# A change to a kernel

A Trainium2 kernel in raw Bass. Each change is traced through the code before it is run; then its result is given, and at the end why.

## The inputs

From the reference program:

~~~python
D_MODEL = 1024
BATCH = 1
SEQ = 512
DEPTH = 2
HEAD_DIM = 64
MLA_HEADS = 6
MLA_NOPE = 64
MLA_ROPE = 32
MLA_V = 64
MLA_Q_LORA = 256
MLA_KV_LORA = 128
NSA_HEADS = 6
NSA_KV_HEADS = 2
NSA_GROUP = NSA_HEADS // NSA_KV_HEADS
NSA_BRANCHES = 3
CMP_LEN = 32
CMP_STRIDE = 16
CMP_HIDDEN = 128
SEL_LEN = 64
SEL_TOPK = 16
WINDOW = 512
SB_HEADS = 4
D_MIX = MLA_HEADS * MLA_V + NSA_HEADS * HEAD_DIM + SB_HEADS * HEAD_DIM
D_FF = 2816
ROPE_THETA = 500000.0
PARTIAL_ROT = HEAD_DIM // 4
Q_BLOCK = 128
EPS = 1e-6
NEG_INF = -1e30
FORCE_SCORE = 1e4
NSA_KV_W = NSA_KV_HEADS * HEAD_DIM
IN_WIDTHS = (MLA_Q_LORA, MLA_KV_LORA, MLA_ROPE,
             NSA_HEADS * HEAD_DIM,
             NSA_KV_W, NSA_KV_W, NSA_KV_W, NSA_KV_W, NSA_KV_W, NSA_KV_W,
             NSA_HEADS * NSA_BRANCHES,
             SB_HEADS * HEAD_DIM, SB_HEADS * HEAD_DIM, SB_HEADS * HEAD_DIM)
D_IN = sum(IN_WIDTHS)
DEPTH_2 = 1
CHUNK = 128
GM_GROUPS = 8
GM_GROUP_DIM = 64
WINDOW_2 = 128
Q_HEADS = 8
def setup_inputs(seed=0):
    out = dict(first_inputs(seed))
    for name, value in second_inputs(seed + 1).items():
        if name != "x":
            out[name + "_2"] = value
    return out
def setup_inputs(seed=0):
    import zlib
    import numpy as np
    out = dict(_drawn_inputs(seed))
    spreads = {}
    factors = {'mla_q_norm': 5.514,
     'mla_kv_norm': 4.479,
     'nsa_gate_bias': 4.326,
     'nsa_cmp_pos_k': 8.0,
     'ffn2_norm': 2.926,
     'attn_norm_g_2': 3.288,
     'gm_v_norm_g_2': 6.896,
     'gm_b_spatial_2': 6.128,
     'attn_sinks_2': 61.112,
     'ffn_norm_g_2': 2.679,
     'router_group_b_2': 3.308,
     'router_expert_b_2': 32.913}
    for name, (base, spread) in spreads.items():
        noise = np.random.default_rng([zlib.crc32(name.encode()), seed]).standard_normal(out[name].shape)
        drawn = base * np.exp(spread * noise) if base else spread * noise
        out[name] = __import__('jax').numpy.asarray(drawn.astype(out[name].dtype))
    for name, factor in factors.items():
        out[name] = (out[name] * factor).astype(out[name].dtype)
    return out
~~~

## The kernel

This version passes the check below. Parts that the changes do not touch are left out, as marked.

~~~python
from contextlib import ExitStack
import numpy as np
import concourse.bass as bass
from concourse import mybir
ALU = mybir.AluOpType
ACT = mybir.ActivationFunctionType
AX = mybir.AxisListType
F32 = mybir.dt.float32
F32R = mybir.dt.float32r
P = 128
S = 512
D = 1024
# ... lines 13 to 15 left out
NEG = -1e30
DEPTH = 2
D_FF = 2816
FS = 256
GC = 0.7978845608028654
HD = 64
C_CQ, C_CKV, C_KR, C_NQ, C_KC, C_VC, C_KS, C_VS, C_KW, C_VW, C_G, C_SQ, C_SK, C_SV, C_END = (
    int(v) for v in np.cumsum([0, 256, 128, 32, 384, 128, 128, 128, 128, 128, 128, 18, 256, 256, 256]))
# ... lines 24 to 30 stand in the diff
    _CONST[_name] = (_CN, _CN + _n)
    _CN += _n
def constant_table():
    t = np.zeros((P, _CN), np.float32)
    def put(name, a):
        a = np.asarray(a, np.float32)
        t[:a.shape[0], _CONST[name][0]:_CONST[name][0] + a.shape[1]] = a
    r = np.arange(P)
    put("ident", np.eye(P))
    put("ones", np.ones((P, P)))
    put("negones", -np.ones((P, P)))
    put("negtri", -1.0 * (r[:, None] >= r[None, :]))
    put("causal", np.concatenate([np.zeros((P, 384)), np.where(r[None, :] <= r[:, None], 0.0, -NEG)], axis=1))
# ... lines 44 to 64 stand in the diff
    put("cmp_mask", np.where(np.arange(31)[None, None, :] * 16 + 31 <= q, 0.0, -NEG).reshape(P, -1))
    put("cmp_valid", (q[:, :, 0] >= 31))
    put("desc4", np.tile(4.0 - np.arange(4), (P, 1)))
    put("desc16", np.tile(16.0 - np.arange(16), (P, 1)))
# ... lines 69 to 77 left out
    rows = np.zeros((32, 384), np.float32)
# ... lines 79 to 84 left out
    put("iota", np.tile(np.arange(P), (P, 1)))
    put("window_row", np.tile(np.where(ok, 0.0, -NEG), (8, 1)))
    return t
MIX = (
    [("cq", 0, 0, "dve"), ("cq", 1, 0, "dve"), ("ckv", 0, 1, "dve"), ("kr", 0, 1, "dve")]
# ... lines 90 to 103 stand in the diff
HEADS = [("mla", h) for h in range(6)] + [("nsa", h) for h in NSA_ORDER]
SB_HEADS = 4
T_LIN = len(MIX)
# ... lines 107 to 109 left out
T_MIX = T_LIN + len(HEADS) + len(OUT_SEQ)
NSL = D_FF // FS
T_FF = NSL * KC
# ... lines 113 to 115 left out
TLF = TL - NHD
N_SPLIT = 10
LAST_TICKET = {}
# ... lines 119 to 138 stand in the diff
UNITS = []
for _kind, _h in HEADS:
    for _i in range(TB):
        br = ["mla"] if _kind == "mla" else ["cmp", "sel", "win"]
# ... lines 143 to 149 left out
XF = 512
# ... lines 151 to 159 left out
def build(nc, a, out):
    with ExitStack() as ctx:
        def sb(name, shape):
            return ctx.enter_context(nc.sbuf_tensor(name, shape, F32))
        def sem(name):
            return ctx.enter_context(nc.semaphore(name))
        const = sb("const", [P, _CN])
        def cst(name, rows=P, lo=0, hi=None):
            c0, c1 = _CONST[name]
            return const[0:rows, c0 + lo:(c1 if hi is None else c0 + hi)]
        ident = cst("ident")
# ... lines 171 to 176 left out
        slot = [sb(f"weights{s}", [P, 2048]) for s in range(3)]
# ... lines 178 to 180 left out
        et = sb("exp_tile", [P, 2, S])
        rt = sb("recip_tile", [P, S])
        place_of["lora"] = nc.sbuf_base
        lora = sb("lora", [P, 4, S])
# ... lines 185 to 187 left out
        arena = sb("arena", [P, 18000])
# ... lines 189 to 194 left out
        cmp_w2 = sb("cmp_w2", [P, 2, HD])
        hid_cmp = sb("hid_cmp", [P, 2, 62])
        cmp_t = sb("cmp_t", [P, 4, 62])
# ... lines 198 to 202 left out
        kcmp_T = sb("kcmp_T", [P, 2, 31])
# ... lines 204 to 225 left out
        off = [0]
        def view(*dims):
            n = int(np.prod(dims))
            v = arena[:, off[0]:off[0] + n]
            off[0] += n
            if len(dims) == 2:
                v = v.rearrange("p (a b) -> p a b", b=dims[1])
            return v
        q6 = view(6, S)
        k6 = view(6, S)
        mv = view(TB, 384)
        nq = view(3, S)
        nk = view(4, S)
        vsw = view(2 * TB, P)
        vs, vw = (vsw.rearrange("p (b t) d -> p b t d", t=2)[:, :, t, :] for t in range(2))
# ... lines 241 to 253 stand in the diff
        k2 = [view(S), rx[:, :, :, :].rearrange("p a b c -> p (a b c)")[:, 0:S]]
        v2 = view(TB, P)
        sig_a_at = off[0]
        sig_a = view(KC, S)
# ... lines 258 to 278 left out
        def split_at(name, shape, region, first=0):
# ... lines 280 to 329 left out
        acc = [ctx.enter_context(nc.psum_tensor(f"acc{i}", [P, S], F32)) for i in range(2)]
        score = [ctx.enter_context(nc.psum_tensor(f"score{i}", [P, S], F32)) for i in range(4)]
# ... lines 332 to 347 left out
        w_loaded = [sem(f"w_loaded{s}") for s in range(3)]
        small_loaded = sem("small_loaded")
        acc_full = sem("acc_full")
        acc_free = [sem(f"acc_free{i}") for i in range(2)]
# ... lines 352 to 368 left out
        lssq_full = sem("lssq_full")
        lrstd_ready = sem("lrstd_ready")
# ... lines 371 to 376 stand in the diff
        o_split = sem("o_split")
        out_hi_ready = sem("out_hi_ready")
        out_split = sem("out_split")
        gate_held = sem("gate_held")
        gelu_pre = sem("gelu_pre")
        gelu_exp = sem("gelu_exp")
# ... lines 383 to 463 left out
        def at(l, per_layer, n):
            return l * per_layer + n
        B1, BM, B2 = 0, T_FF, T_FF + T_MIX
# ... lines 467 to 470 left out
        def mix_full(l, n):
            return full_at(l, FM, n if n <= T_LIN else n - NHD)
# ... lines 473 to 484 left out
        w_uq, w_ukv = dmajor("mla_w_uq"), dmajor("mla_w_ukv")
# ... lines 486 to 494 left out
        def s3(s, c, n):
            return slot[s][:, 0:c * n].rearrange("p (c n) -> p c n", n=n)
# ... lines 497 to 520 left out
        def _(sp):
# ... lines 522 to 558 left out
            def ffn(l, ph):
                def load(s, sl, ap):
# ... lines 561 to 564 left out
                    sp.dma_start(s3(s, KC, FS) if s < 2 else s3(2, 2, D), ap).then_inc(w_loaded[s], 16)
# ... lines 566 to 573 left out
            def mix_loads(l):
                wi = w_in[l]
                def cols(s, c0, n, at_=0, w=256):
                    sp.dma_start(s3(s, KC, w)[:, :, at_:at_ + n], wi[:, :, c0:c0 + n]).then_inc(w_loaded[s], 16)
                for n in range(NLM):
# ... lines 579 to 581 left out
                    else:
                        if n - 3 < N_SPLIT:
                            sp.wait_ge(mix_w_split, at(l, N_SPLIT, n - 2))
                        else:
                            sp.wait_ge(acc_full, mix_full(l, LAST_TICKET[n - 3] + 1))
# ... lines 587 to 596 left out
                    elif n == 3:
                        for g in range(2):
                            cols(s, C_NQ + HD * (3 * g + 2), HD, at_=64 * g)
                        cols(s, C_KC, 128, at_=128)
# ... lines 601 to 610 stand in the diff
                        cols(s, C_VS, 128)
                        cols(s, C_VW, 128, at_=128)
                    elif n == 6:
                        cols(s, C_KW, 128, w=128)
                    elif n == 7:
                        cols(s, C_SQ, 256)
                    elif n == 8:
                        cols(s, C_SK, 256)
# ... lines 619 to 627 stand in the diff
                            sp.dma_start(s3(s, 16, P)[q * HD:(q + 1) * HD], w1[q]).then_inc(w_loaded[s], 16)
                    elif n != Q_LOAD:
                        j = P_LOAD.index(n)
                        oc = slice(j * 256, (j + 1) * 256)
                        sp.dma_start(s3(s, 6, 256)[:, 0:3, :], w_out[l][:, 0:3, oc]).then_inc(w_loaded[s], 16)
                        for g in range(2):
                            r0 = 384 + 192 * g
                            sp.dma_start(s3(s, 6, 256)[g * HD:(g + 1) * HD, 3:6, :],
                                         a["w_out"][l, r0:r0 + 192, oc].rearrange("(c p) f -> p c f", p=HD)
                                         ).then_inc(w_loaded[s], 16)
                    else:
                        sp.dma_start(s3(s, 2, D), w_out[l][:, 6:8, :]).then_inc(w_loaded[s], 16)
# ... lines 640 to 646 left out
            for n, (name, c0) in enumerate(SECOND):
# ... lines 648 to 653 left out
                else:
                    sp.wait_ge(acc_full, full_at(L, 0, LAST2[n - 3] + 1))
                if name == "q":
                    for c in range(2):
                        for g in range(2):
                            h = c0 // 128 + c + 4 * g
                            sp.dma_start(s3(s, KC, 256)[:, :, 128 * c + 64 * g:128 * c + 64 * g + 64],
                                         w_in2[:, :, 1024 + HD * h:1024 + HD * h + HD]).then_inc(w_loaded[s], 16)
# ... lines 662 to 670 left out
                else:
                    first = {"u": 0, "v": 512, "kv": 1536, "gate": 1792}[name]
# ... lines 673 to 715 left out
                sp.wait_ge(y_ready, b + 1)
                sp.dma_start(y_tok[:, b, :], y_got[:, 2 * b, :]).then_inc(y_stored, 16)
            sp.wait_ge(y_stored, 16 * TB)
# ... lines 719 to 728 stand in the diff
        for i in range(3):
            EVAC["nq", i] = (nq[:, i, :], -HD ** -0.5)
        for i in range(2):
            EVAC["sq", i] = (sq_T[:, i, :], HD ** -0.5)
# ... lines 733 to 743 stand in the diff
            eng.wait_ge(acc_free[n % 2], free_at(l, base, n + 2))
        def unit_info(n):
            kind, h, i, br, first, last = UNITS[n]
            blk = slice(i * P, (i + 1) * P)
# ... lines 748 to 767 left out
        def swa_info(n):
            h, i = SWA_UNITS[n]
            g, c = h // 4, h % 4
            lo = max(0, i - 1)
# ... lines 772 to 776 left out
        K_TILE = {"sel": (1, 0), "win": (2, 3)}
# ... lines 778 to 780 left out
        def _(pe):
# ... lines 782 to 798 left out
            def slices(l, ph):
                base, gub = (B1, B2)[ph], ph * 2 * NSL
                def half(sl, w):
# ... lines 802 to 806 left out
                    first = isinstance(sl, int) and sl + w == 0
                    hi, lo = [t[:, :].rearrange("p (c n) -> p c n", n=FS) for t in (w_hi[w], w_lo[w])]
# ... lines 809 to 830 left out
                def down(sl, par, last):
# ... lines 832 to 834 left out
                    hi, lo = [t[:, :].rearrange("p (c n) -> p c n", n=D) for t in (w_hi[tile], w_lo[tile])]
# ... lines 836 to 845 left out
            def linear(ps, s, width, col, m_cols, rhs, n_k, ready=None, chunk_ready=h_ready):
                for kc in range(n_k):
                    if ready is not None:
                        pe.wait_ge(chunk_ready, ready + kc + 1)
                    m = mm(ps[0:m_cols, :], s3(s, n_k, width)[:, kc, col:col + m_cols], rhs[:, kc, :],
                           start=kc == 0, stop=kc == n_k - 1)
                return m
# ... lines 853 to 877 left out
            def attend(l, per, u0, n_units, info, s_done, fr, fbase, head0):
# ... lines 879 to 906 left out
                for n in range(n_units + 1):
# ... lines 908 to 910 left out
                        turns(n)
                    if n >= 1:
# ... lines 913 to 929 stand in the diff
                    if ld is not None and ld < N_SPLIT:
                        pe.wait_ge(mix_w_split, at(l, N_SPLIT, ld + 1))
                    elif ld is not None:
                        s = ld % 3
                        slot_wait(s, l, NSL + sum(MIX_DMAS[s:ld + 1:3]))
# ... lines 935 to 942 left out
                    if (name, i) == ("kc", 0):
                        pe.wait_ge(rstd_T_ready, l + 1)
                        pe.wait_ge(lsq_ready, l + 1)
# ... lines 946 to 961 stand in the diff
                        m = linear_split(ps, ld, 256, 128 * i, 128, at(l, 3 * KC, KC) if n == 0 else None)
                    elif name == "nq" or name in ("ckv", "vc"):
                        m = linear_split(ps, ld, 224 if name == "ckv" else 256, 0, 128)
                    elif name == "kr":
# ... lines 966 to 972 left out
                    elif name == "gate":
                        pe.sem_inc(gate_held, 1)
                        for b in range(TB):
                            m = nc.tensor.transpose(ps[:, b * 18:(b + 1) * 18], lora[0:18, 3, b * P:(b + 1) * P],
# ... lines 977 to 1004 stand in the diff
                    m.then_inc(acc_full, 1)
# ... lines 1006 to 1011 stand in the diff
                    r, c = slice((h % 2) * HD, (h % 2) * HD + HD), h // 2
                    if h >= 2:
# ... lines 1014 to 1031 left out
                def sb_values(h):
                    r = slice((h % 2) * HD, (h % 2) * HD + HD)
                    ps = acc_wait(l, BM, OUT_T["sb", h])
# ... lines 1035 to 1038 left out
                    m.then_inc(acc_full, 1)
                def out_first(c):
# ... lines 1041 to 1045 left out
                    ps = acc_wait(l, BM, OUT_T["p", c])
                    for kc in range(6):
                        cols = slice(kc * 256 + (c % 2) * P, kc * 256 + (c % 2) * P + P)
                        hi, lo = out_hi[j % 2][:, cols], out_lo[P_LOAD[j] % 3][:, cols]
# ... lines 1050 to 1138 left out
            def linear2(n, name, i, ld, kcs=range(KC), ready=None):
                ps = acc_wait(L, 0, n) if kcs[0] == 0 else acc[n % 2]
                pe.wait_ge(sec_split, ld + 1)
                hi, lo = (h_hi, h_lo) if name == "u" else mix_h
# ... lines 1143 to 1288 left out
            def gate_or_up(t, bank, n, q):
                for j in range(2):
                    pe.wait_ge(x_lo_ready[t], n * 2 + j + 1)
                    hi, lo = (w[t][j][:, :].rearrange("p (c f) -> p c f", f=XF) for w in (x_hi, x_lo))
# ... lines 1293 to 1303 left out
            def down_x(n, extra=None):
                pe.wait_ge(xhid_split, n + 1)
                pe.wait_ge(yslot_ready, n + 1)
                for j in range(2):
# ... lines 1308 to 1312 left out
                    hi, lo = (w[t][j][:, :].rearrange("p (c d) -> p c d", d=D) for w in (x_hi, x_lo))
# ... lines 1314 to 1364 left out
        def _(act):
# ... lines 1366 to 1446 left out
            def attend(l, per, u0, n_units, info, fr, fbase, head0, dest, sink):
                def exps(n):
# ... lines 1449 to 1453 left out
                    src = probs[:, n % 3, 0:w] if sink else score[st][:, 0:w]
                    fn(probs[:, n % 3, 0:w], src, ACT.Exp, scale=-1.0, bias=stats[:, 0, st:st + 1],
                       accum_out=stats[:, 1, st:st + 1]).then_inc(exp_ready, 1)
                def evac_turn(n):
# ... lines 1458 to 1461 left out
                    fn(probs_T[:, n % 2, 0:w], turn[n % 2][:, 0:w], ACT.Copy).then_inc(pt_ready, 1)
                def head_out(n):
                    u = info(n)
                    if u["end"]:
                        t, c = head0 + u["head"], u["head"] // 2
                        act.wait_ge(pv_done, at(l, per, u0 + n + 1))
                        fn(dest[u["out"], c, :], acc[t % 2][u["out"], :], ACT.Copy
                           ).then_inc(acc_free[t % 2], 1)
                        if u["head"] % 2 == 1:
                            act.drain()
                            fn(o_hi[:, c, :], dest[:, c, :], ACT.Copy).then_inc(o_hi_ready, 1)
# ... lines 1473 to 1481 left out
            def mix(l):
                split_mix(l, 1)
                row_scale(l * 3 + 1)
# ... lines 1485 to 1494 stand in the diff
                            t, _ = EVAC[name, i]
                            for j in range(2):
                                cols = slice(j * 256, (j + 1) * 256)
                                m = fn(t[:, cols], acc[n % 2][:, cols], ACT.Copy, scale=rstd_T[:, 2 * i + j:2 * i + j + 1])
# ... lines 1499 to 1501 left out
                        m.then_inc(acc_free[n % 2], 1)
                    if ld is not None and ld + 2 < N_SPLIT and LAST_TICKET[ld] == n:
                        split_mix(l, ld + 2)
                    if (name, i) in GELU_AT:
                        act.wait_ge(gelu_pre, at(l, 2, 2 - GELU_AT[name, i]))
                        fn(cmp_t[:, 2, :], cmp_t[:, 1, :], ACT.Tanh, scale=GC).then_inc(gelu_exp, 1)
# ... lines 1508 to 1512 left out
                    if (name, i) == ("ckv", 0):
                        taken(act, l, BM, n)
                        fn(probs[:, :, :], lora[:, 0:3, :], ACT.Square).then_inc(lsq_ready, 1)
                    if (name, i) == ("ks", 0):
                        act.wait_ge(lssq_full, l + 1)
                        fn(et[:, 0, :], turn[0][:, :], ACT.Ln, scale=1.0 / 256, bias=eps[:, :])
# ... lines 1519 to 1524 stand in the diff
                attend(l, NU, 0, NU, unit_info, l, BM, T_LIN, o_T, False)
                def split_out(j):
                    ld = P_LOAD[j]
                    act.wait_ge(w_loaded[ld % 3], at(l, 16 * SLOT_DMAS[ld % 3], 16 * (NSL + sum(MIX_DMAS[ld % 3:ld + 1:3]))))
                    if j >= 2:
                        act.wait_ge(acc_full, mix_full(l, OUT_T["p", 2 * j - 3] + 1))
                    fn(out_hi[j % 2][:, :], slot[ld % 3][:, 0:1536], ACT.Copy).then_inc(out_hi_ready, 1)
# ... lines 1532 to 1543 left out
                def shares(h):
                    act.wait_ge(suffix_full, at(l, SB_HEADS, h + 1))
                    if h >= 2:
                        act.wait_ge(acc_full, mix_full(l, OUT_T["sb", h - 2] + 1))
# ... lines 1548 to 1550 left out
                def sb_out(h):
                    t = OUT_T["sb", h]
                    act.wait_ge(acc_full, mix_full(l, t + 1))
                    r = slice((h % 2) * HD, (h % 2) * HD + HD)
                    fn(o_T[r, 6 + h // 2, :], acc[t % 2][r, :], ACT.Copy).then_inc(acc_free[t % 2], 1)
# ... lines 1556 to 1647 left out
            for n, (name, i, ld) in enumerate(SEC_T):
# ... lines 1649 to 1681 left out
                if name == "route":
# ... lines 1683 to 1692 left out
                    for j in range(2 * TB):
                        act.wait_ge(htok_full, j + 1)
                        fn(h_tok[:, j // 2, (j % 2) * S:(j % 2 + 1) * S], turn[j % 2][:, :], ACT.Copy,
                           scale=rstd_T[:, j // 2:j // 2 + 1]).then_inc(htok_ready, 1)
# ... lines 1697 to 1778 left out
        def _(dve):
# ... lines 1780 to 1794 left out
            def low(l, nth, c):
                hi, lo = mix_h if nth == 1 else (h_hi, h_lo)
# ... lines 1797 to 1942 left out
            def mix(l):
# ... lines 1944 to 1948 left out
                def compressed_in(kv):
                    ps = turn[kv]
                    dve.drain()
                    dve.wait_ge(hidc_full, at(l, 2, 2 - kv))
                    V.tensor_copy(bias_c[:, kv:kv + 1], ps[:, 62:63])
                    dve.drain()
                    V.tensor_scalar(cmp_t[:, 0, :], ps[:, 0:62], bias_c[:, kv:kv + 1], None, ALU.add)
                    dve.drain()
                    gelu_pre_ops(cmp_t[:, 0, :], cmp_t[:, 1, :])
                def compressed_out(kv):
# ... lines 1959 to 1964 stand in the diff
                        dve.drain()
                        dve.wait_ge(acc_full, mix_full(l, n + 1))
                    if (name, i) == ("cq", 0):
                        dve.wait_ge(rstd_ready, l * 3 + 2)
                    if who == "dve" and (name, i) in EVAC:
                        t, sc = EVAC[name, i]
                        r = t.shape[0]
                        V.scalar_tensor_tensor(t, ps[0:r, :], sc, rstd[0:r, :], ALU.mult, ALU.mult
                                               ).then_inc(acc_free[n % 2], 1)
                    if name == "gate":
                        V.tensor_tensor(gates[:, :, :], ps[:, 0:72].rearrange("p (b g) -> p b g", g=18),
                                        gbias[:, bass.ds(l, 1), :].broadcast_to([P, TB, 18]), ALU.add
                                        ).then_inc(acc_free[n % 2], 1)
# ... lines 1978 to 1983 left out
                        V.tensor_tensor(g3, g3, cst("cmp_valid").unsqueeze(2).broadcast_to([P, TB, 6]), ALU.mult)
                        dve.wait_ge(lrstd_ready, l + 1)
                        for c in range(3):
                            m = V.scalar_tensor_tensor(lora[:, c, :], lora[:, c, :],
# ... lines 1988 to 2019 stand in the diff
                    return m_op(lambda t: t[:, 1, P:2 * P], cst("strict"))
                def softplus(h):
# ... lines 2022 to 2035 left out
                def add_out(part, c):
                    t = OUT_T[part, c]
                    dve.wait_ge(acc_full, mix_full(l, t + 1))
                    V.tensor_tensor(x_T[:, c, :], acc[t % 2][:, :], x_T[:, c, :], ALU.add).then_inc(acc_free[t % 2], 1)
# ... lines 2040 to 2121 left out
                V.reciprocal(rx[:, 12, :, 8:9], rx[:, 12, :, 7:8])
                dve.drain()
                V.tensor_tensor(rx[:, 12, :, 9:10], rx[:, 12, :, 8:9], rx[:, 11, :, 0:1], ALU.mult)
# ... lines 2125 to 2131 stand in the diff
                V.tensor_copy(x_T[:, c, :], turn[c % 2][:, :]).then_inc(x_final, 1)
                dve.drain()
            for l in range(DEPTH):
# ... lines 2135 to 2145 left out
            def turned_weights(i):
                n = T2["wst", i]
                dve.wait_ge(acc_full, full_at(L, 0, n + 1))
                V.tensor_tensor(ws_T[:, 4 * i:4 * i + 4, :], acc[n % 2][:, :].rearrange("p (g t) -> p g t", t=P),
                                cst("tril").unsqueeze(1).broadcast_to([P, 4, P]), ALU.mult
                                ).then_inc(acc_free[n % 2], 1)
            def evac_u(i):
                n = T2["u", i]
                dve.wait_ge(acc_full, full_at(L, 0, n + 1))
                V.scalar_tensor_tensor(u_T[:, i, :], acc[n % 2][:, :], 0.5, rt[:, :], ALU.mult, ALU.mult
                                       ).then_inc(acc_free[n % 2], 1)
            def norm_both():
                def scaled(chunks):
                    for c in chunks:
                        V.scalar_tensor_tensor(h_T[:, c, :], x_T[:, c, :], g_both[:, 1, c:c + 1],
                                               rt[:, :], ALU.mult, ALU.mult).then_inc(h_ready, 1)
# ... lines 2162 to 2464 left out
        def _(pool):
# ... lines 2466 to 2507 left out
def kernel(**inputs):
# ... lines 2509 to 2511 left out
    arrays, args = {}, {}
    tensors = {**inputs, "const": constant_table()}
    for name, value in tensors.items():
        v = np.ascontiguousarray(value)
        arrays[f"in_{name}"] = v
        args[name] = nc.dram_tensor(f"in_{name}", v.shape, mybir.dt.from_np(v.dtype), kind="ExternalInput").ap()
# ... lines 2518 to 2521 left out
~~~

## The check

Each version is built for the chip and then run in the instruction-level simulator with its race detector on. The run must end, and the outputs must be finite and agree with the reference within bounds. A version can fail by a data race, a semaphore race, a deadlock, NaN or inf, wrong values, a read of memory that it has not written, or a refusal by the build. The simulator fills memory that was never written with NaN and refuses most reads of bytes that still belong to an earlier tile.

## Change 1, to the kernel above

~~~diff
--- before.py
+++ after.py
@@ -24,7 +24,7 @@
 _CONST = {}
 _CN = 0
 for _name, _n in (("ident", 128), ("ones", 128), ("negones", 128), ("negtri", 128), ("causal", 512),
-                  ("strict", 128), ("tril", 128), ("r_mla", 96), ("r_nsa", 128), ("cos_mla", 512),
+                  ("strict", 128), ("tril", 128), ("cos_mla", 512),
                   ("sin_mla", 512), ("cos_nsa", 512), ("sin_nsa", 512), ("cmp_mask", 4 * 31),
                   ("cmp_valid", 4), ("desc4", 4), ("desc16", 16), ("group_rows", 4 * 128),
                   ("bucket_rows", 384), ("window_row", 384), ("tok_ids", 16), ("iota", 128)):
@@ -44,21 +44,16 @@
     put("strict", r[:, None] < r[None, :])
     put("tril", r[:, None] <= r[None, :])
     pos = np.arange(S, dtype=np.float32)
-    def rope(rows, start, half):
+    def rope(start, half):
         freq = np.float32(500000.0) ** (-np.arange(half, dtype=np.float32) / np.float32(half))
         ang = (pos[:, None] * freq[None, :].astype(np.float32)).astype(np.float32).T
-        rot = np.zeros((rows, rows), np.float32)
-        c, s = np.ones((rows, S), np.float32), np.zeros((rows, S), np.float32)
+        c, s = np.ones((P, S), np.float32), np.zeros((P, S), np.float32)
         for b in start:
-            for i in range(half):
-                rot[b + half + i, b + i] = -1.0
-                rot[b + i, b + half + i] = 1.0
             c[b:b + 2 * half] = np.concatenate([np.cos(ang), np.cos(ang)])
-            s[b:b + 2 * half] = np.concatenate([np.sin(ang), np.sin(ang)])
-        return rot, c, s
-    for name, args in (("mla", (96, (64,), 16)), ("nsa", (128, (0, 64), 8))):
-        rot, c, s = rope(*args)
-        put("r_" + name, rot)
+            s[b:b + 2 * half] = np.concatenate([-np.sin(ang), np.sin(ang)])
+        return c, s
+    for name, args in (("mla", ((0, 32, 64, 96), 16)), ("nsa", ((0, 64), 8))):
+        c, s = rope(*args)
         put("cos_" + name, c)
         put("sin_" + name, s)
     q = (np.arange(TB)[None, :, None] * P + r[:, None, None])
@@ -90,14 +85,11 @@
     + [("nq", 0, 2, "dve"), ("nq", 1, 2, "dve"), ("nq", 2, 3, "dve"), ("kc", 0, 3, "dve")]
     + [("vc", 0, 4, "dve"), ("ks", 0, 4, "dve"), ("vsw", 0, 5, "act"), ("vsw", 1, 5, "act")]
     + [("kw", 0, 6, "dve"), ("gate", 0, None, "dve")]
-    + [("sq", 0, 7, "dve"), ("rope", 10, None, "dve"), ("sq", 1, 7, "dve"), ("xs_v", 0, None, "act")]
-    + [("xs_v", 1, None, "act"), ("sk", 0, 8, "dve"), ("rope", 7, None, "dve"), ("sk", 1, 8, "dve")]
-    + [("rope", 8, None, "dve"), ("xs_k", 0, None, "act"), ("sv", 0, 9, "act"), ("xs_k", 1, None, "act")]
-    + [("rope", 9, None, "dve"), ("sv", 1, 9, "act"), ("rope", 11, None, "dve"), ("rope", 12, None, "dve")]
-    + [("uq", 0, 12, "act"), ("kn", 0, 13, "act"), ("uq", 1, 12, "act"), ("rope", 0, None, "dve")]
-    + [j for h in range(1, 5) for j in (("kn", h, 13, "act"), ("uq", h + 1, 12, "act"), ("rope", h, None, "dve"))]
-    + [("kn", 5, 13, "act"), ("mv", 0, 13, "act"), ("rope", 5, None, "dve"), ("mv", 1, 13, "act")]
-    + [("rope", 6, None, "dve"), ("mv", 2, 13, "act"), ("mv", 3, 13, "act"), ("cmp", 0, None, "act")]
+    + [("sq", 0, 7, "dve"), ("sq", 1, 7, "dve"), ("sk", 0, 8, "dve"), ("sk", 1, 8, "dve")]
+    + [("sv", 0, 9, "act"), ("sv", 1, 9, "act"), ("ur", 0, 12, "dve"), ("un", 0, 12, "act"), ("ur", 1, 12, "dve")]
+    + [("un", 1, 12, "act"), ("un", 2, 12, "act"), ("kn", 0, 13, "act"), ("kn", 1, 13, "act"), ("kn", 2, 13, "act")]
+    + [("mv", 0, 13, "act"), ("mv", 1, 13, "act"), ("mv", 2, 13, "act"), ("mv", 3, 13, "act")]
+    + [("cmp", 0, None, "act"), ("cmp", 1, None, "act")]
 )
 TICKET = {(j[0], j[1]): i for i, j in enumerate(MIX)}
 NSA_ORDER = (0, 3, 1, 4, 2, 5)
@@ -119,20 +111,24 @@
 for _i, _j in enumerate(MIX):
     if _j[2] is not None:
         LAST_TICKET[_j[2]] = _i
-MIX_DMAS = [1, 3, 4, 3, 1, 2, 1, 1, 1, 1, 2, 2, 1, 1, 3, 3, 3, 1, 3]
+MIX_DMAS = [1, 3, 4, 3, 1, 2, 1, 1, 1, 1, 2, 2, 4, 2, 3, 3, 3, 1, 3]
 W_OUT0 = 14
 NLM = len(MIX_DMAS)
-COMPRESS_AFTER = {("sk", 1): (1, 0, 8), ("rope", 8): (1, 8, 16), ("sv", 1): (0, 0, 8), ("rope", 11): (0, 8, 16)}
-GELU_IN_AT = {("rope", 9): 1, ("rope", 0): 0}
-GELU_AT = {("sv", 1): 1, ("uq", 2): 0}
-GELU_OUT_AT = {("rope", 12): 1, ("rope", 2): 0}
-LAST_TICKET[10] = TICKET["xs_k", 0]
-LAST_TICKET[11] = TICKET["rope", 12]
+COMPRESS_AFTER = {("sk", 1): (1, 0, 8), ("sv", 0): (1, 8, 16), ("sv", 1): (0, 0, 16)}
+GELU_IN_AT = {("sv", 1): 1, ("un", 0): 0}
+GELU_AT = {("sv", 1): 1, ("un", 1): 0}
+GELU_OUT_AT = {("ur", 0): 1, ("un", 2): 0}
+LAST_TICKET[10] = TICKET["sv", 1]
+LAST_TICKET[11] = TICKET["ur", 0]
+ROPE_AFTER = {("vc", 0): "kc", ("ks", 0): "nq0", ("vsw", 0): "nq1", ("vsw", 1): "nq2", ("sq", 0): "kr", ("sq", 1): "ks",
+              ("sk", 0): "kw"}
+N_ROPE = 9
+SWAP_MLA = [i ^ 16 for i in range(32)]
+SWAP_NSA = [i ^ 8 for i in range(16)] + list(range(16, 32))
 P_LOAD, Q_LOAD = (14, 15, 16, 18), 17
 for _j, _n in enumerate(P_LOAD):
     LAST_TICKET[_n] = OUT_T["p", 2 * _j + 1]
 LAST_TICKET[Q_LOAD] = OUT_T["q", KC - 1]
-N_ROPE = 13
 W_DONE = {n % 3: LAST_TICKET[n] + 1 for n in range(NLM - 3, NLM)}
 SLOT_DMAS = [2 * NSL + sum(MIX_DMAS[s::3]) for s in range(3)]
 SB_PLACE = {0: (0, 0), 1: (1, P), 2: (2, 0), 3: (1, 0)}
@@ -241,13 +237,12 @@
         sq_T = view(2, S)
         sk_T = view(2, S)
         sv = view(TB, 256)
-        pairs, pos_at, cmp_in = [], [], []
+        pairs, pos_at = [], []
+        off[0] = 16384
         for _ in range(2):
-            first = off[0]
-            pairs.append(view(2, S))
-            pos_at.append(view(16, 2)[:, :, 0])
-            cmp_in.append(first)
-        assert cmp_in[1] + 2 * S + 31 + 16 * 30 < 18000
+            pairs.append(view(3, 256).rearrange("p g (r i) -> p g r i", i=32))
+            pos_at.append(pairs[-1][:, 2, :, 0:2].rearrange("p r h -> p h r"))
+        assert off[0] <= 18000
         off[0] = 2048
         vtok = view(TB, S)
         q2 = view(4, S)
@@ -371,6 +366,7 @@
         lora_ready = sem("lora_ready")
         rope_ready = sem("rope_ready")
         gate_exp = sem("gate_exp")
+        xs_ready = sem("xs_ready")
         rstd_turned = sem("rstd_turned")
         rstd_T_ready = sem("rstd_T_ready")
         o_hi_ready = sem("o_hi_ready")
@@ -601,10 +597,10 @@
                         with nc.allow_non_contiguous_dma(reason="small parameters"):
                             sp.dma_start(cmp_w2[:, 0, :], a["nsa_cmp_w2_k"][l]).then_inc(small_loaded, 16)
                             sp.dma_start(cmp_w2[:, 1, :], a["nsa_cmp_w2_v"][l]).then_inc(small_loaded, 16)
-                            sp.dma_start(pos_at[0], a["nsa_cmp_pos_k"][l].rearrange("(c q) d -> (q d) c", q=2)
-                                         ).then_inc(small_loaded, 16)
-                            sp.dma_start(pos_at[1], a["nsa_cmp_pos_v"][l].rearrange("(c q) d -> (q d) c", q=2)
-                                         ).then_inc(small_loaded, 16)
+                            for h in range(2):
+                                for k, w in enumerate(("nsa_cmp_pos_k", "nsa_cmp_pos_v")):
+                                    sp.dma_start(pos_at[k][:, h, :], a[w][l, 16 * h:16 * h + 16].rearrange(
+                                        "(r q) d -> (q d) r", q=2)).then_inc(small_loaded, 16)
                     elif n == 4:
                         cols(s, C_VC, 256)
                     elif n == 5:
@@ -619,9 +615,16 @@
                     elif n == 9:
                         cols(s, C_SV, 256)
                     elif n == 12:
-                        sp.dma_start(s3(s, 2, 576), w_uq[l]).then_inc(w_loaded[s], 16)
+                        for kc in range(2):
+                            for at_, d0, d1 in ((0, 0, HD), (384, HD, 96)):
+                                sp.dma_start(s3(s, 2, 576)[:, kc, at_:at_ + 6 * (d1 - d0)].rearrange("p (h x) -> p h x", h=6),
+                                             w_uq[l][:, kc, :].rearrange("p (h x) -> p h x", h=6)[:, :, d0:d1]
+                                             ).then_inc(w_loaded[s], 16)
                     elif n == 13:
-                        sp.dma_start(s3(s, 1, 768), w_ukv[l]).then_inc(w_loaded[s], 16)
+                        for t in range(2):
+                            sp.dma_start(slot[s][:, 384 * t:384 * t + 384].rearrange("p (h x) -> p h x", h=6),
+                                         w_ukv[l][:, 0, :].rearrange("p (h t x) -> p h t x", h=6, t=2)[:, :, t, :]
+                                         ).then_inc(w_loaded[s], 16)
                     elif n < 12:
                         w1 = a["nsa_cmp_w1_k" if n == 11 else "nsa_cmp_w1_v"][l].rearrange("(c q d) j -> q d c j", q=2, d=HD)
                         for q in range(2):
@@ -719,10 +722,9 @@
         N_PARAMS = 16 * (3 * DEPTH - 1 + 4 + 2 * DEPTH + 11)
         L = DEPTH
         OUT_HEADS = [("mla", h) for h in range(6)] + [("nsa", h) for h in range(6)]
-        ROPES = ([(q6[0:96, h, :], "mla", ("uq", h)) for h in range(6)]
-                 + [(lora[0:96, 3, :], "mla", ("kr", 0))]
-                 + [(nq[:, c, :], "nsa", ("nq", c)) for c in range(3)]
-                 + [(nk[:, i, :], "nsa", (n, 0)) for i, n in enumerate(("kc", "ks", "kw"))])
+        ROPES = {"nq0": nq[:, 0, :], "nq1": nq[:, 1, :], "nq2": nq[:, 2, :],
+                 "kc": nk[:, 0, :], "ks": nk[:, 1, :], "kw": nk[:, 2, :]}
+        Q_SCALE = -96.0 ** -0.5
         EVAC = {("cq", 0): (lora[:, 0, :], 1.0), ("cq", 1): (lora[:, 1, :], 1.0), ("ckv", 0): (lora[:, 2, :], 1.0),
                 ("kr", 0): (lora[0:96, 3, :], 1.0), ("kc", 0): (nk[:, 0, :], 1.0), ("ks", 0): (nk[:, 1, :], 1.0),
                 ("kw", 0): (nk[:, 2, :], 1.0), ("vc", 0): (nk[:, 3, :], 1.0)}
@@ -733,11 +735,6 @@
             EVAC["sk", i] = (sk_T[:, i, :], 1.0)
             EVAC["sv", i] = (sv[:, 2 * i:2 * i + 2, :].rearrange("p a b -> p (a b)"), 1.0)
             EVAC["vsw", i] = (vsw[:, 4 * i:4 * i + 4, :].rearrange("p a b -> p (a b)"), 1.0)
-            EVAC["xs_k", i] = (pairs[0][:, i, :], 1.0)
-            EVAC["xs_v", i] = (pairs[1][:, i, :], 1.0)
-        for i in range(6):
-            EVAC["uq", i] = (q6[0:96, i, :], -96.0 ** -0.5)
-            EVAC["kn", i] = (k6[0:HD, i, :], 1.0)
         for i in range(TB):
             EVAC["mv", i] = (mv[:, i, :], 1.0)
         def taken(eng, l, base, n):
@@ -913,17 +910,15 @@
                         values(n - 1)
             def mix(l):
                 def compress(kv, j0, j1):
-                    name, ld = (("xs_k", 11), ("xs_v", 10))[kv]
+                    ld = (11, 10)[kv]
                     if j0 == 0:
                         slot_wait(ld % 3, l, NSL + sum(MIX_DMAS[ld % 3:ld + 1:3]))
-                        pe.wait_ge(small_loaded, at(l, 64, 64))
-                        for g in range(2):
-                            taken(pe, l, BM, TICKET[name, g])
+                        pe.wait_ge(small_loaded, at(l, 96, 96))
+                        pe.wait_ge(xs_ready, at(l, 2, 2 - kv))
                     w1 = s3(ld % 3, 16, P)
                     for c in range(j0, j1):
-                        src = arena[:, cmp_in[kv] + 2 * c:cmp_in[kv] + 2 * c + 3 * S]
                         m = mm(turn[kv][:, 0:93].rearrange("p (g w) -> p g w", g=3), w1[:, c, :],
-                               src.rearrange("p (g t) -> p g t", t=S)[:, :, 0:481:16], start=c == 0, stop=c == 15)
+                               pairs[kv][:, :, c % 8, c // 8:c // 8 + 31], start=c == 0, stop=c == 15)
                     if j1 == 16:
                         m.then_inc(hidc_full, 1)
                 for n, (name, i, ld, who) in enumerate(MIX):
@@ -946,16 +941,9 @@
                         for j in range(2):
                             mm(turn[0][:, :], cst("ones"), probs[:, j, :], start=j == 0, stop=j == 1)
                         mm(turn[1][:, :], cst("ones"), probs[:, 2, :], start=True, stop=True).then_inc(lssq_full, 1)
-                    if name == "uq" and i == 0:
+                    if name == "ur" and i == 0:
                         pe.wait_ge(lora_ready, l + 1)
-                    if name == "rope":
-                        taken(pe, l, BM, TICKET[ROPES[i][2]])
-                    if name == "xs_k":
-                        pe.wait_ge(rope_ready, at(l, len(ROPES), 1))
-                    if name == "xs_v":
-                        taken(pe, l, BM, TICKET["vc", 0])
-                    if name == "cmp":
-                        pe.wait_ge(rope_ready, at(l, N_ROPE, N_ROPE))
+                    if name == "cmp" and i == 0:
                         pe.wait_ge(hidc_ready, at(l, 2, 2))
                     ps = acc_wait(l, BM, n)
                     if name in ("cq", "sq", "sk") or (name == "nq" and i < 2):
@@ -977,28 +965,21 @@
                                                     cst("ident", rows=18, hi=18))
                     elif name == "sv":
                         m = by_token_split(ps, ld, 256, 0, 256, (2 * i, 2 * i + 1))
-                    elif name == "uq":
-                        m = linear(ps, s, 576, 96 * i, 96, lora, 2)
+                    elif name in ("ur", "un"):
+                        w = s3(s, 2, 576)[:, :, slice(P * i, P * i + P) if name == "un" else slice(
+                            384 + P * i, min(512 + P * i, 576))]
+                        for kc in range(2):
+                            m = mm(ps[0:w.shape[2], :], w[:, kc, :], lora[:, kc, :], start=kc == 0, stop=kc == 1)
                     elif name == "kn":
-                        m = mm(ps[0:HD, :], s3(s, 1, 768)[:, 0, 128 * i:128 * i + HD], lora[:, 2, :],
-                               start=True, stop=True)
+                        m = mm(ps[:, :], s3(s, 1, 768)[:, 0, P * i:P * i + P], lora[:, 2, :], start=True, stop=True)
                     elif name == "mv":
-                        wv = slot[s][:, 0:768].rearrange("p (h t d) -> p h t d", t=2, d=HD)[:, :, 1, :]
+                        wv = slot[s][:, 384:768]
                         m = mm(ps[:, 0:384], lora[:, 2, i * P:(i + 1) * P], wv, start=True, stop=True)
-                    elif name == "rope":
-                        t, kind, _ = ROPES[i]
-                        r = 96 if kind == "mla" else P
-                        m = mm(ps[0:r, :], cst("r_" + kind, rows=r), t, start=True, stop=True)
-                    elif name in ("xs_k", "xs_v"):
-                        src = nk[:, 0 if name == "xs_k" else 3, :]
-                        pick = cst("ident", lo=i * HD, hi=(i + 1) * HD)
-                        mm(ps[0:HD, :], pick, src, start=True, stop=True)
-                        mm(ps[HD:P, 0:S - 1], pick, src[:, 1:S], start=True, stop=True)
-                        m = mm(ps[HD:P, S - 1:S], pick, src[:, 0:1], start=True, stop=True)
+                    elif (name, i) == ("cmp", 0):
+                        for g in range(2):
+                            m = mm(ps[g * HD:(g + 1) * HD, 0:31], cmp_w2[:, 0, :], hid_cmp[:, 0, g * 31:g * 31 + 31],
+                                   start=True, stop=True)
                     elif name == "cmp":
-                        for g in range(2):
-                            mm(ps[g * HD:(g + 1) * HD, 0:31], cmp_w2[:, 0, :], hid_cmp[:, 0, g * 31:g * 31 + 31],
-                               start=True, stop=True)
                         for g in range(2):
                             m = mm(ps[0:31, 64 + g * HD:128 + g * HD], hid_cmp[:, 1, g * 31:g * 31 + 31],
                                    cmp_w2[:, 1, :], start=True, stop=True)
@@ -1006,6 +987,8 @@
                     if (name, i) in COMPRESS_AFTER:
                         compress(*COMPRESS_AFTER[name, i])
                 taken(pe, l, BM, TICKET["cmp", 0])
+                taken(pe, l, BM, TICKET["cmp", 1])
+                pe.wait_ge(rope_ready, at(l, N_ROPE, N_ROPE))
                 attend(l, NU, 0, NU, unit_info, exp_ready, l, BM, T_LIN)
                 pe.wait_ge(exp_ready, at(l, NU, NU))
                 def remaining(h):
@@ -1485,10 +1468,16 @@
                 for n, (name, i, ld, who) in enumerate(MIX):
                     if who == "act":
                         act.wait_ge(acc_full, mix_full(l, n + 1))
-                        if name == "cmp":
+                        if (name, i) == ("cmp", 0):
                             for g in range(2):
                                 r = slice(g * HD, (g + 1) * HD)
-                                fn(kcmp_T[r, g, :], acc[n % 2][r, 0:31], ACT.Copy, scale=0.5)
+                                m = fn(kcmp_T[r, g, :], acc[n % 2][r, 0:31], ACT.Copy, scale=0.5)
+                        elif name in ("un", "kn"):
+                            for g in range(2):
+                                t = (q6 if name == "un" else k6)[0:HD, 2 * i + g, :]
+                                m = fn(t, acc[n % 2][g * HD:(g + 1) * HD, :], ACT.Copy,
+                                       scale=Q_SCALE if name == "un" else 1.0)
+                        elif name == "cmp":
                             m = fn(vcmp[0:31, :, :].rearrange("p a b -> p (a b)"), acc[n % 2][0:31, 64:192], ACT.Copy,
                                    scale=0.5)
                         elif name in ("vsw", "sv"):
@@ -1519,6 +1508,17 @@
                         fn(et[:, 1, :], turn[1][:, :], ACT.Ln, scale=1.0 / 128, bias=eps[:, :])
                         act.drain()
                         fn(et[:, :, :], et[:, :, :], ACT.Exp, scale=-0.5).then_inc(lrstd_ready, 1)
+                    if name in ("ks", "kw"):
+                        kv = name == "ks"
+                        if kv:
+                            taken(act, l, BM, TICKET["vc", 0])
+                        else:
+                            act.wait_ge(rope_ready, at(l, N_ROPE, 1))
+                        for g in range(2):
+                            src = nk[g * HD:(g + 1) * HD, 3 if kv else 0, :].rearrange("p (i r s) -> p s r i", r=8, s=2)
+                            for q in range(2):
+                                m = fn(pairs[kv][q * HD:(q + 1) * HD, g, :, :], src[:, q, :, :], ACT.Copy)
+                        m.then_inc(xs_ready, 1)
                     if name == "gate":
                         taken(act, l, BM, n)
                         fn(gates_e[:, :, :], gates[:, :, :], ACT.Exp, scale=-1.0).then_inc(gate_exp, 1)
@@ -1959,6 +1959,32 @@
                     dve.wait_ge(gelu_exp, at(l, 2, 2 - kv))
                     V.scalar_tensor_tensor(hid_cmp[:, kv, :], cmp_t[:, 2, :], 1.0, cmp_t[:, 0, :], ALU.add, ALU.mult
                                            ).then_inc(hidc_ready, 1)
+                def turn_pairs(which):
+                    dve.drain()
+                    if which == "kr":
+                        r, t = slice(HD, 96), lora[HD:96, 3, :]
+                        V.stream_shuffle(rt[r, :], t, SWAP_MLA)
+                        cos, sin = cst("cos_mla")[r, :], cst("sin_mla")[r, :]
+                    else:
+                        r, t = slice(0, P), ROPES[which]
+                        V.stream_shuffle(rt[:, :], t, SWAP_NSA)
+                        cos, sin = cst("cos_nsa"), cst("sin_nsa")
+                    dve.drain()
+                    V.tensor_tensor(t, t, cos, ALU.mult)
+                    V.tensor_tensor(rt[r, :], rt[r, :], sin, ALU.mult)
+                    dve.drain()
+                    if which in ("ks", "kw"):
+                        own, other = K_TILE["sel" if which == "ks" else "win"]
+                        dve.wait_ge(xs_ready, at(l, 2, 2))
+                        V.tensor_tensor(nk[HD:P, other, :], t[HD:P, :], rt[HD:P, :], ALU.add)
+                        V.tensor_tensor(nk[0:HD, own, :], t[0:HD, :], rt[0:HD, :], ALU.add)
+                        V.memset(nk[0:HD, other, :], 0.0)
+                        dve.drain()
+                        V.memset(nk[HD:P, own, :], 0.0).then_inc(rope_ready, 1)
+                    elif which == "kr":
+                        V.tensor_tensor(t, t, rt[r, :], ALU.add)
+                    else:
+                        V.tensor_tensor(t, t, rt[:, :], ALU.add).then_inc(rope_ready, 1)
                 for n, (name, i, ld, who) in enumerate(MIX):
                     ps = acc[n % 2]
                     if who == "dve":
@@ -1988,32 +2014,32 @@
                                                        lgains[:, bass.ds(l, 1), c:c + 1][:, 0, :],
                                                        et[:, c // 2, :], ALU.mult, ALU.mult)
                         m.then_inc(lora_ready, 1)
-                    elif name == "rope":
-                        t, kind, _ = ROPES[i]
-                        r = t.shape[0]
-                        V.tensor_tensor(rt[0:r, :], ps[0:r, :], cst("sin_" + kind, rows=r), ALU.mult
-                                        ).then_inc(acc_free[n % 2], 1)
-                        V.tensor_tensor(t, t, cst("cos_" + kind, rows=r), ALU.mult)
+                    elif name == "ur":
+                        rows, tmp = (P, HD)[i], et[:, 0, :]
+                        V.stream_shuffle(rt[0:rows, :], ps[0:rows, :], SWAP_MLA)
+                        V.scalar_tensor_tensor(tmp[0:rows, :], ps[0:rows, :], Q_SCALE, cst("cos_mla", rows=rows),
+                                               ALU.mult, ALU.mult).then_inc(acc_free[n % 2], 1)
                         dve.drain()
-                        if i == 6:
-                            V.tensor_tensor(k6[HD:96, :, :], t[HD:96, :].unsqueeze(1).broadcast_to([32, 6, S]),
-                                            rt[HD:96, :].unsqueeze(1).broadcast_to([32, 6, S]), ALU.add
-                                            ).then_inc(rope_ready, 1)
-                        elif i >= 11:
-                            own, other = K_TILE["sel" if i == 11 else "win"]
-                            V.tensor_tensor(nk[HD:P, other, :], t[HD:P, :], rt[HD:P, :], ALU.add)
-                            V.tensor_tensor(nk[0:HD, own, :], t[0:HD, :], rt[0:HD, :], ALU.add)
-                            V.memset(nk[0:HD, other, :], 0.0)
-                            dve.drain()
-                            V.memset(nk[HD:P, own, :], 0.0).then_inc(rope_ready, 1)
-                        else:
-                            V.tensor_tensor(t, t, rt[0:r, :], ALU.add).then_inc(rope_ready, 1)
+                        V.scalar_tensor_tensor(rt[0:rows, :], rt[0:rows, :], Q_SCALE, cst("sin_mla", rows=rows),
+                                               ALU.mult, ALU.mult)
+                        dve.drain()
+                        for g in range(rows // 32):
+                            r = slice(32 * g, 32 * g + 32)
+                            m = V.tensor_tensor(q6[HD:96, 4 * i + g, :], tmp[r, :], rt[r, :], ALU.add)
+                        m.then_inc(rope_ready, 1)
+                        dve.drain()
                     if (name, i) in GELU_IN_AT:
                         compressed_in(GELU_IN_AT[name, i])
                     if (name, i) in GELU_OUT_AT:
                         compressed_out(GELU_OUT_AT[name, i])
                     if ld is not None and ld + 2 < N_SPLIT and LAST_TICKET[ld] == n:
                         split_mix(l, ld + 2)
+                    if (name, i) in ROPE_AFTER:
+                        turn_pairs(ROPE_AFTER[name, i])
+                    if (name, i) == ("sv", 1):
+                        dve.wait_ge(acc_full, mix_full(l, n + 1))
+                        V.tensor_copy(k6[HD:96, :, :], lora[HD:96, 3, :].unsqueeze(1).broadcast_to([32, 6, S])
+                                      ).then_inc(rope_ready, 1)
                 attend(l, NU, 0, NU, unit_info, False)
                 def strictly(m_op):
                     m_op(lambda t: t[:, 0:3, 0:P], cst("strict").unsqueeze(1).broadcast_to([P, 3, P]))
@@ -2125,7 +2151,7 @@
             V.memset(eps_sq[:, :], EPS * EPS)
             V.memset(kcmp_T[:, :, :], 0.0)
             V.memset(vcmp[:, :, :], 0.0)
-            V.memset(arena[:, cmp_in[1] + 2 * S:18000], 0.0)
+            V.memset(arena[:, 16384:18000], 0.0)
             V.memset(eps[:, :], EPS).then_inc(eps_ready, 1)
             for c in range(KC):
                 dve.wait_ge(xt_full, c + 1)
~~~

### Trace

1. Hunks in order.
- Constants: `r_mla` and `r_nsa` removed. Cos/sin tables take P rows, and sin carries the sign in its first half.
- `MIX`: the `rope`, `xs_*` and `uq` tickets go; `ur`, `un`, a three-ticket `kn` and a split `cmp` come in.
- Tables: `MIX_DMAS[12]=4`, `[13]=2`, the compress and GELU positions, `ROPE_AFTER`, `N_ROPE=9`, the shuffle masks.
- Arena: `pairs` at 16384, each `[P,3,8,32]`; `pos_at` lies inside them.
- New semaphore `xs_ready`.
- SP: four pos DMAs; split loads 12 and 13.
- `ROPES` becomes a dict; EVAC loses some entries.
- PE: compress source, waits, `ur`/`un`/`kn`/`mv`/`cmp`.
- ACT: `un`/`kn`/`cmp` evacuation, `pairs` copies.
- DVE: `turn_pairs`, `ur`, the k6 copy, a larger memset.

2. Does the ticket count keep bank parity? The new list has 4+4+4+2+4+5+5+4+2 = 34 entries; the old one had 54. Both are even, so `T_LIN` keeps the acc bank alternation. Each ticket needs one `acc_free` increment. `ur` puts it on the second PSUM reader, `un`/`kn` on the last of two copies. `cmp` 0 now assigns `m = fn(kcmp_T...)`, and `cmp` 1 assigns its own. The count is whole.

3. Does the rotation stay equal? The old matmul gave out[i] = -x[half+i] and out[half+i] = x[i], times sin. The new one shuffles with `i ^ 16` and multiplies by [-sin, sin], the same terms. For NSA the mask swaps rows 0..15 of every 32-group, including rows 32..47 and 96..111, but starts are (0, 64), so sin is 0 there and cos is 1. For `kr`, rows 64..95 use the table written by start 64. Equal.

4. Loads. `w_uq` per kc: nope to columns 0..383 as h*64, rope to 384..575 as h*32; 2×2 = 4 DMAs, matching `MIX_DMAS[12]`. `w_ukv`: t=0 to 0..383, t=1 to 384..767; 2 DMAs. `ur` 0 takes 384..512 (heads 0..3), `ur` 1 takes 512..576 (64 rows, heads 4, 5); DVE writes `q6[HD:96, 4 * i + g, :]`. `un` i takes heads 2i and 2i+1, split by g on ACT. `mv` reads `slot[s][:, 384:768]`, the old value order. Small parameters: 2+4 = 6 DMAs, so `at(l, 96, 96)` agrees.

5. Does compress read the right tokens? The old source was token 2c+16w, with the next token on the upper partitions. The new copy places token 16i+2r+s at `pairs[s half, g, r, i]`; the matmul reads r = c%8, i = c//8 + w. c=0: token 16w. c=9: r=1, i=w+1, token 16w+18. c=15: r=7, i up to 31. Right, and inside 32. Position c lands at `[2, c%8, c//8]`, which is window 0 of group 2, turn column 62. The other group-2 columns are unused, and `V.memset(arena[:, 16384:18000], 0.0)` covers them.

6. Arena: 2 × 768 = 1536 words, 16384..17920, under the assert of 18000. The named views before it end at 15360. Whether the split tiles of the omitted `split_at` lines reach into 16384..17920 is not printed. The old layout kept its pos columns at 16384..16415 and 17440..17471, and its second source read the zeroed words above. Part of the new span thus had other owners at most in time, and the printed lines show no overlap. The memset against the pos DMA: the old memset began at 17440, over `pos_at[1]`, so an order was needed there as well; the lines that give it are left out.

7. Are `nk[0]` and `nk[3]` read before being overwritten? ACT at `ks` runs `taken(act, l, BM, TICKET["vc", 0])`, copies `nk[3]` to `pairs[1]` and raises `xs_ready` to 1. At `kw` it waits `rope_ready` ≥ 1, which is the first DVE rope (`kc`, after `vc`), copies `nk[0]` and reaches 2. DVE's `ks` and `kw` paths overwrite those tiles only after `dve.wait_ge(xs_ready, at(l, 2, 2))`. PE for v waits 1 and for k waits 2. Only ACT increments, in FIFO order, so the values have one meaning. The same `xs_ready` wait also orders PE's write of `turn[1]` behind ACT's Ln reading that bank at `ks`.

8. `rope_ready` in order: kc 1, nq0 2, nq1 3, nq2 4, (kr none), ks 5, kw 6, k6 copy 7, ur0 8, ur1 9. That is `N_ROPE`; layer 1 starts from 9. PE waits 9 before `attend`, which covers every DVE write, and `taken` on both `cmp` tickets covers ACT's q6, k6, mv and vcmp writes by FIFO.

9. Deadlock? DVE at `sq` 1 waits on ACT at `kw`. ACT there needs load 8 for its split, which SP issues after six splits, all earlier; so ACT proceeds. At `sv` 1, DVE's `compressed_in(1)` needs `hidc_full` 1, given by PE after `sv` 0. ACT's tanh at `sv` 1 needs that, and DVE's `compressed_out(1)` at `ur` 0 comes after. For k: PE compresses after `sv` 1, DVE enters at `un` 0, ACT tanh at `un` 1, DVE out at `un` 2, PE waits at `cmp` 0. No cycle. `cmp_t` is rewritten at `un` 0 only after `compressed_out(1)`.

10. Slot reuse. Load 13 replaces load 10 after `sv` 1's `acc_full`; compress(1,8,16) was issued before that matmul, and the Trainium skill's TensorE page has matmuls complete in program order. Load 14 replaces 11 after `ur` 0, behind compress(0). Both hold.

11. Could the k6 copy clobber something still in use before the split linears end? `dve.wait_ge(acc_full, mix_full(l, n + 1))` at `sv` 1 puts it after the last split linear. `ur` and `un` writes wait on later tickets.

12. DVE hazards. The vector page says the automatic flush does not make a same-engine read-after-write safe. `turn_pairs` drains on entry, after the shuffle, and before the add; `ur` drains likewise. The kr result meets several drains before the k6 copy. `et` is read at `gate` and reused by `ur` on the same engine; ACT's later writes come behind PE's rope wait.

13. Operand legality. The shuffle reads PSUM at 4-byte dtype; the vector page's table lists STREAM_SHUFFLE with PSUM operands at 1×. Each `ur` op has at most one PSUM tensor. `q6[HD:96]` adds take `tmp[r]` and `rt[r]`, in one quadrant. The shuffle spans 128, 64 or 32 partitions at starts 0 or 64, whole groups of 32. Whether the builder adds a further rule is not shown. `rt` is now written from `vc` onward; the old first rope was after `sq` 0, and any reader of `rt` in omitted mix lines between the two is not visible.

14. Weighing: no printed line yields a fault. The riskiest new access is DVE's overwrite of `nk[.., other]` against ACT's pair copies, closed by the `xs_ready` wait for 2. Residual doubt lies in the arena span from 16384 and the earlier `rt` writes, both against omitted lines. The forecast is a pass.

Verdict before the run: it passes the check (chance of passing: 79 in 100).

### Result

The version passed the check. It also gave the right result on a Trainium2 chip.

## Why change 1 passed

A near version failed with a data race:

~~~text
RaceCondition: Single-core race (core 0)
WRITE(cmp_t) without proper synchronization with prior op READ(cmp_t) which is Activation instruction #126, but this WRITE is only synchronized with Activation instructions through #123.
Prior Instruction I-9358 : ACT Activation wait:S[gelu_pre]>=1 out=[dt.float32@cmp_t_set+124:[[248, 128], [1, 62]]] in=[dt.float32@cmp_t_set+62:[[248, 128], [1, 62]], 0, 0.7978845608028654, 0] func=ActivationFunctionType.Tanh  update:S[gelu_exp]++1
Current Instruction I-12792 : DVE TensorTensor out=[dt.float32@cmp_t_set+62:[[248, 128], [1, 62]]] in=[dt.float32@cmp_t_set:[[248, 128], [1, 62]], dt.float32@cmp_t_set:[[248, 128], [1, 62]]] op=AluOpType.mult 
~~~

From that version to this one:

~~~diff
--- before.py
+++ after.py
@@ -116,7 +116,7 @@
 NLM = len(MIX_DMAS)
 COMPRESS_AFTER = {("sk", 1): (1, 0, 8), ("sv", 0): (1, 8, 16), ("sv", 1): (0, 0, 16)}
-GELU_IN_AT = {("sv", 1): 1, ("ur", 0): 0}
+GELU_IN_AT = {("sv", 1): 1, ("un", 0): 0}
 GELU_AT = {("sv", 1): 1, ("un", 1): 0}
-GELU_OUT_AT = {("ur", 0): 1, ("un", 1): 0}
+GELU_OUT_AT = {("ur", 0): 1, ("un", 2): 0}
 LAST_TICKET[10] = TICKET["sv", 1]
 LAST_TICKET[11] = TICKET["ur", 0]
~~~

The tightest place is `cmp_t`, one scratch tile used by both GELU passes. `compressed_in` writes `cmp_t[:, 0, :]` and then `cmp_t[:, 1, :]`; ACT's Tanh reads `cmp_t[:, 1, :]` into `cmp_t[:, 2, :]`; `compressed_out` waits on `gelu_exp` and reads tiles 2 and 0. Only that wait puts DVE behind ACT's read.

In the DVE loop the `GELU_IN_AT` test stands before the `GELU_OUT_AT` test. The near version had `("ur", 0): 0` in the first table and `("ur", 0): 1` in the second, so `compressed_in(0)` ran before `compressed_out(1)`. The message shows this: the Tanh I-9358 reads at `cmp_t_set+62`, and the DVE multiply I-12792 writes those bytes while synchronized only through Activation #123, not #126. By the code, `cmp_t[:, 0, :]` would also have been overwritten before `compressed_out(1)` used it.

Here `GELU_IN_AT = {("sv", 1): 1, ("un", 0): 0}` moves the second entry one ticket later, after `ur` 0, so `dve.wait_ge(gelu_exp, at(l, 2, 2 - kv))` for value 1 comes first. The kernel before the change kept the same order: `("rope", 12): 1` came out before `("rope", 0): 0` went in. Moving the last output from `("un", 1)` to `("un", 2)` is likely not needed for this; not run separately. The deciding rule comes from the code, confirmed by the message.

The trace in hindsight. Step 9 decided it: "`cmp_t` is rewritten at `un` 0 only after `compressed_out(1)`" is exactly the order that the near version lost. It took one sentence there, and step 14 named the `nk` overwrite as the riskiest access instead.

Steps 6 and 13 left open the arena span from 16384, the memset against the pos DMA, and the earlier `rt` writes, which rest on left-out lines, and builder rules on the shuffle, which are not shown; the pass settles these for the build and simulator, and the right result on the chip was reported separately. The last claim of step 12, on ACT's later `et` writes, also leans on left-out lines.

To carry over. When stages that share one scratch tile are moved to new points of an unrolled loop, check that the wait ending the first pass is issued before the second pass's first write, including the order of the tests within one loop turn.
